# A change to a kernel

A Trainium2 kernel in Tile for eight cores. Each change is traced through the code before it is run; then its result is given, and at the end why.

## The inputs

From the reference program:

~~~python
D_MODEL = 2048
BATCH = 1
SEQ = 512
DEPTH = 2
CHUNK = 64
HEAD_DIM = 64
D_MIX = D_MODEL
A_HEADS = (D_MIX // 2) // HEAD_DIM
A_WIDTH = A_HEADS * HEAD_DIM
A_LEFT_CHUNKS = 8
A_BAND = (A_LEFT_CHUNKS + 1) * CHUNK
MAX_REL_DIST = 128
B_HEADS = (D_MIX - A_WIDTH) // HEAD_DIM
B_WIDTH = B_HEADS * HEAD_DIM
B_KV_HEADS = max(1, B_HEADS // 8)
B_KV_WIDTH = B_KV_HEADS * HEAD_DIM
B_WINDOW = 128
B_BAND_CHUNKS = max(1, B_WINDOW // CHUNK)
B_BAND = B_BAND_CHUNKS * CHUNK
ROPE_THETA = 10000.0
EPS = 1e-6
NEG = -1e30
COL_SIZES = [A_WIDTH, A_WIDTH, A_WIDTH, A_WIDTH, B_WIDTH, B_KV_WIDTH, B_KV_WIDTH, B_WIDTH]
D_IN = sum(COL_SIZES)
SPLITS = [int(v) for v in np.cumsum(COL_SIZES)[:-1]]
kernel_name = "hybrid_chunked_relbias_swa_sink_gated"
_drawn_inputs = setup_float32
def setup_float32(seed: int = 0) -> dict:
    key = jax.random.key(0)
    ks = jax.random.split(key, 8)
    x = jax.random.normal(ks[0], (BATCH, SEQ, D_MODEL), jnp.float32)
    norm_g = 1.0 + 0.02 * jax.random.normal(ks[1], (DEPTH, D_MODEL), jnp.float32)
    w_in = jax.random.normal(ks[2], (DEPTH, D_MODEL, D_IN), jnp.float32) * (D_MODEL ** -0.5)
    a_rel_bias = 0.1 * jax.random.normal(ks[3], (DEPTH, A_HEADS, 2 * MAX_REL_DIST + 1), jnp.float32)
    b_sinks = 0.5 * jax.random.normal(ks[4], (DEPTH, B_HEADS), jnp.float32)
    w_out = jax.random.normal(ks[5], (DEPTH, D_MIX, D_MODEL), jnp.float32) * (D_MIX ** -0.5)
    final_norm_g = 1.0 + 0.02 * jax.random.normal(ks[6], (D_MODEL,), jnp.float32)
    return {"x": x, "norm_g": norm_g, "w_in": w_in, "a_rel_bias": a_rel_bias,
            "b_sinks": b_sinks, "w_out": w_out, "final_norm_g": final_norm_g}
def setup_float32(seed=0):
    import zlib
    import numpy as np
    out = dict(_drawn_inputs(seed))
    spreads = {}
    factors = {'norm_g': 8.0, 'a_rel_bias': 8.0, 'b_sinks': 8.0, 'final_norm_g': 2.79}
    for name, (base, spread) in spreads.items():
        noise = np.random.default_rng([zlib.crc32(name.encode()), seed]).standard_normal(out[name].shape)
        drawn = base * np.exp(spread * noise) if base else spread * noise
        out[name] = __import__('jax').numpy.asarray(drawn.astype(out[name].dtype))
    for name, factor in factors.items():
        out[name] = (out[name] * factor).astype(out[name].dtype)
    return out
def setup_inputs():
    return {k: jnp.asarray(v).astype(jnp.bfloat16) for k, v in setup_float32(0).items()}
~~~

## The kernel

This version passes the check below.

~~~python
import numpy as np
import ml_dtypes
from concourse import mybir, bass
BF = mybir.dt.bfloat16
HF = mybir.dt.float16
F32 = mybir.dt.float32
I32 = mybir.dt.int32
OP = mybir.AluOpType
AF = mybir.ActivationFunctionType
AX = mybir.AxisListType
PE = mybir.EngineType.PE
D = 2048
S = 512
KT = 16
EPS = 1e-6
GROUPS = [list(range(8))]
C_I, C_J = 0, 128
F_R, F_COS, F_SIN = 0, 128, 640
F_W = 1152
WID = 258
class Sched:
    def __init__(self, now, slots):
        self.now, self.streams, self.events = now, [], {}
        self.slots = {k: [0.0] * n for k, n in slots.items()}
    def add(self, pri, gen):
        self.streams.append([pri, len(self.streams), 0.0, None, gen])
    def post(self, key, delay=0.0):
        self.events[key] = self.now + delay
    def rel(self, res, delay, n=1):
        self.slots[res] += [self.now + delay] * n
    def _ready(self, st):
        c = st[3]
        if c is None:
            return st[2]
        if c[0] == "need":
            return max(st[2], self.events[c[1]]) if c[1] in self.events else None
        free = sorted(self.slots[c[1]])
        return max(st[2], free[c[2] - 1]) if len(free) >= c[2] else None
    def run(self):
        while self.streams:
            best, soon = None, None
            for st in sorted(self.streams, key=lambda a: (a[0], a[1])):
                t = self._ready(st)
                if t is None:
                    continue
                if t <= self.now:
                    best = st
                    break
                soon = t if soon is None else min(soon, t)
            if best is None:
                assert soon is not None, [(a[0], a[3]) for a in self.streams]
                self.now = soon
                continue
            c = best[3]
            if c is not None and c[0] == "acq":
                self.slots[c[1]] = sorted(self.slots[c[1]])[c[2]:]
            best[3] = None
            v = next(best[4], None)
            if v is None:
                self.streams.remove(best)
            elif v[0] == "pe":
                self.now += v[1]
            elif v[0] == "wait":
                best[2] = self.now + v[1]
            elif v[0] == "at":
                best[2] = v[1]
            else:
                best[3] = v
def mm(n):
    return ("pe", n / 1.95)
def input_shard_spec():
    return {"w_out": (None, None, ("core_a", "core_b", "hbm"))}
def _consts():
    c = np.zeros((128, 256), np.float32)
    c[:, C_I:C_I + 128] = np.eye(128)
    c[:, C_J:C_J + 128] = np.eye(128)[::-1]
    f = np.zeros((128, F_W), np.float32)
    rot = np.zeros((64, 64), np.float32)
    for i in range(32):
        rot[i, i + 32] = -1.0
        rot[i + 32, i] = 1.0
    f[0:64, F_R:F_R + 64] = rot.T
    f[64:128, F_R + 64:F_R + 128] = rot.T
    inv = 1.0 / (10000.0 ** (np.arange(0, 64, 2, dtype=np.float32) / 64))
    ang = np.arange(S, dtype=np.float32)[None, :] * inv[:, None]
    f[:, F_COS:F_COS + S] = np.tile(np.cos(ang), (4, 1))
    f[:, F_SIN:F_SIN + S] = np.tile(np.sin(ang), (4, 1))
    return c.astype(ml_dtypes.bfloat16), f
def kernel(tc, ins, outs):
    nc = tc.nc
    x, norm_g, w_in = ins["x"], ins["norm_g"], ins["w_in"]
    relb, sinks, w_out, fg = ins["a_rel_bias"], ins["b_sinks"], ins["w_out"], ins["final_norm_g"]
    out = outs[0]
    pid = nc.sync.partition_id()
    pidv = nc.vector.partition_id()
    pidg = nc.gpsimd.partition_id()
    cb, cf = _consts()
    cdram = nc.inline_tensor(cb, name="consts_tbl")
    fdram = nc.inline_tensor(cf, name="consts_f32")
    edram = nc.dram_tensor("ext_bias", [4, 384], BF)
    with (
        tc.sbuf_pool(name="big", bufs=1) as big,
        tc.sbuf_pool(name="wk", bufs=2) as wk,
        tc.psum_pool(name="pp", bufs=1) as pp,
    ):
        cst = big.tile([128, 256], BF, name="cst")
        fst = big.tile([128, F_W], F32, name="fst")
        rot16 = big.tile([128, 128], HF, name="rot16")
        id16 = big.tile([128, 128], HF, name="id16")
        identf = big.tile([128, 128], F32, name="identf")
        ident, anti = cst[:, C_I:C_I + 128], cst[:, C_J:C_J + 128]
        xo = big.tile([128, 4, 256], BF, name="xo")
        W = [big.tile([128, KT, 768], BF, name=f"w{l}") for l in range(2)]
        KVP = [big.tile([128, KT, 128], BF, name=f"kvp{l}") for l in range(2)]
        WO = [big.tile([128, KT, 256], BF, name=f"wo{l}") for l in range(2)]
        graw = big.tile([16, 2, 128], BF, name="graw")
        xraw = [big.tile([128, 2064], BF, name=f"xraw{i}", tag=f"mg{i}") for i in range(2)]
        nc.scalar.dma_start(out=cst[:], in_=cdram[:, :])
        nc.scalar.dma_start(out=xraw[0][:, 0:D], in_=x[0, 0:128, :])
        nc.scalar.dma_start(out=graw[:, 0, :], in_=norm_g[0].rearrange("(t p) -> t p", p=128))
        def load_w(l, k0, n):
            src = w_in[l].rearrange("(k p) c -> p k c", p=128)
            a = src[:, k0:k0 + n, 0:5120].rearrange("p k (s c) -> p k s c", c=1024)
            made = []
            for k in range(n):
                made.append(nc.sync.dma_start(
                    out=W[l][:, k0 + k, 0:640].rearrange("p (s c) -> p s c", c=128),
                    in_=a[:, k, :, bass.ds(pid * 128, 128)]))
            made.append(nc.sync.dma_start(out=W[l][:, k0:k0 + n, 640:768],
                                          in_=src[:, k0:k0 + n, bass.ds(pid * 128 + 5376, 128)]))
            kvr = wk.tile([128, n, 256], BF, name="kvr", tag="kvr", bufs=4)
            made.append(nc.sync.dma_start(out=kvr[:], in_=src[:, k0:k0 + n, 5120:5376]))
            sel = kvr[:].rearrange("p k (s c) -> p k s c", s=2)
            eng, me = ((nc.vector, pidv), (nc.gpsimd, pidg))[l]
            eng.tensor_copy(
                KVP[l][:, k0:k0 + n, :].rearrange("p k (s c) -> p k s c", s=2),
                sel[:, :, :, bass.ds((me // 4) * 64, 64)])
            return made
        nc.sync.dma_start(out=graw[0:2, 1, :], in_=norm_g[1, bass.ds(pid * 256, 256)].rearrange("(t p) -> t p", p=128))
        nc.sync.dma_start(out=graw[2:4, 1, :], in_=norm_g[0, bass.ds(pid * 256, 256)].rearrange("(t p) -> t p", p=128))
        nc.sync.dma_start(out=xraw[1][:, 0:D], in_=x[0, 128:256, :])
        nc.sync.dma_start(out=xo[:], in_=x[0, :, bass.ds(pid * 256, 256)].rearrange("(b p) d -> p b d", p=128))
        rbt = big.tile([4, 257], BF, name="rbt")
        for l in range(2):
            nc.sync.dma_start(out=rbt[2 * l:2 * l + 2, :], in_=relb[l, bass.ds(pid * 2, 2), :])
        for k0 in range(0, 8, 2):
            load_w(0, k0, 2)
        for k0 in range(8, 16, 2):
            load_w(0, k0, 2)
        nc.sync.dma_start(out=fst[:], in_=fdram[:, :])
        onesq = big.tile([128, 128], BF, name="onesq")
        onesb = big.tile([128, 1], BF, name="onesb")
        nc.vector.memset(onesq[:], 1.0)
        nc.vector.memset(onesb[:], 1.0)
        nc.vector.tensor_copy(id16[:], ident)
        gT = big.tile([128, 20], F32, name="gT")
        gps = pp.tile([128, 20], BF, name="gps", tag="po", bufs=1)
        nc.tensor.transpose(gps[:, 0:16], graw[:, 0, :], cst[0:16, C_I:C_I + 16])
        nc.tensor.transpose(gps[:, 16:20], graw[0:4, 1, :], cst[0:4, C_I:C_I + 4])
        nc.vector.tensor_copy(gT[:], gps[:])
        nc.vector.tensor_copy(identf[:], ident)
        nc.vector.tensor_copy(rot16[:], fst[:, F_R:F_R + 128])
        ext = big.tile([4, 384], BF, name="ext")
        cneg = big.tile([4, 1], F32, name="cneg")
        Tb = big.tile([128, 2, 2, 256], BF, name="Tb")
        nc.vector.memset(ext[:], 0.0)
        nc.vector.tensor_copy(cneg[:], rbt[:, 256:257])
        nc.vector.tensor_scalar(ext[:, 0:256], rbt[:, 1:257], cneg[:], 8.0, OP.subtract, OP.mult)
        nc.scalar.dma_start(out=edram[:, :], in_=ext[:])
        nc.scalar.dma_start(out=Tb[:].rearrange("p l h q -> p (l h) q"),
                          in_=bass.AP(edram, 0, [[1, 128], [384, 4], [1, 256]]))
        nc.gpsimd.memset(Tb[0:64, :, :, 0:64], -1e30)
        skr = big.tile([128, 2], BF, name="skr")
        skf = big.tile([128, 2], F32, name="skf")
        sk8 = big.tile([128, 2], F32, name="sk8")
        for l in range(2):
            for h in range(2):
                nc.sync.dma_start(out=skr[h * 64:(h + 1) * 64, l:l + 1],
                                  in_=sinks[l:l + 1, bass.ds(pid * 2 + h, 1)].to_broadcast([64, 1]))
        nc.vector.tensor_copy(skf[:], skr[:])
        nc.vector.tensor_scalar(sk8[:], skr[:], 8.0, None, OP.mult)
        gfb = big.tile([128, 256], BF, name="gfb")
        nc.sync.dma_start(out=gfb[:], in_=fg[bass.ds(pid * 256, 256)].unsqueeze(0).to_broadcast([128, 256]))
        XG = [[big.tile([128, 8, WID], HF, name=f"xg{l}_{i}") for i in range(4)] for l in range(2)]
        MG = [[None] * 4, [None] * 4]
        QKH = [big.tile([128, 2, S], HF, name="qkh")] * 2
        QKL = big.tile([128, 2, S], HF, name="qkl")
        QB = [big.tile([128, 8, 2, 64], HF, name="qb")] * 2
        KB = [big.tile([128, S], HF, name="kb")] * 2
        QBL = big.tile([128, 8, 2, 64], HF, name="qbl")
        KBL = big.tile([128, S], HF, name="kbl")
        VT = [big.tile([128, S], HF, name="vt")] * 2
        RH = [big.tile([128, 2, S], HF, name="rh")] * 2
        VV = [big.tile([128, 4, 4, 128], HF, name=f"vv{l}") for l in range(2)]
        x1o = big.tile([128, 2, S], HF, name="x1o")
        for t in (QB[0][64:128, :, 1, :], QBL[64:128, :, 1, :], KB[0][64:128, :], KBL[64:128, :],
                  VV[0][:, :, :, 64:128], VV[1][:, :, :, 64:128]):
            nc.gpsimd.memset(t, 0.0)
        nstream = [0]
        def gather(dst, src, n=None):
            n = n or src.shape[1]
            dst, src = dst[:, :, 0:n], src[:, 0:n]
            nstream[0] += 1
            with tc.collective(replica_groups=GROUPS, shared_outs=[dst], sems=1, stream=f"g{nstream[0]}") as cc:
                (recv,) = cc.sems
                inc = cc.remote_dma_broadcast_einops(dst, src, remote_sem=recv, repeat="R p f -> S p R f")
                cc.wait_inc(recv, inc, acquire=[dst])
        mhalf = big.tile([128, 1], F32, name="mhalf")
        nc.gpsimd.memset(mhalf[:], -0.5)
        def rsqrt_mean(ss):
            v, y = (wk.tile([128, 1], F32, name=f"rs_{c}", tag=f"rs_{c}", bufs=4) for c in "vy")
            nc.gpsimd.tensor_scalar(v[:], ss, 1.0 / D, EPS, OP.mult, OP.add)
            nc.gpsimd.tensor_tensor(y[:], v[:], mhalf[:], OP.pow)
            return y
        def put_ss(pay, ss):
            v = pay[:, 256:258].bitcast(BF)
            nc.vector.tensor_copy(v[:, 0:1], ss)
            nc.vector.tensor_tensor(v[:, 1:2], ss, v[:, 0:1], OP.subtract)
        def sum_ss(g):
            ss = wk.tile([128, 1], F32, name="sstot", tag="sstot")
            nc.vector.tensor_reduce(ss[:], g[:, :, 256:258].bitcast(BF), axis=AX.XY, op=OP.add)
            return ss
        SS, RB, GT, FF = {}, {}, {}, {}
        sch = Sched(14000.0, {"s": 3, "pt": 2, "pj": 2, "po": 1})
        last = [None]
        def two(ap):
            return ap.rearrange("p (a t) -> p a t", a=2)
        def new_pay():
            return wk.tile([128, WID], HF, name="pay", tag="pay", bufs=4)
        def first_direct(i):
            h = XG[0][i]
            for half in range(2):
                tag = ("pt", "pt", "po", "pt")[2 * i + half]
                tp = pp.tile([128, 8, 128], BF, name="tp", tag=tag, bufs=1 if tag == "po" else 2)
                for j in range(8):
                    k = half * 8 + j
                    nc.tensor.transpose(tp[:, j, :], xraw[i][:, k * 128:(k + 1) * 128], ident)
                if i == 0 or half == 0:
                    nc.vector.tensor_tensor(
                        h[:, half * 4:half * 4 + 4, 0:256].rearrange("p r (a t) -> p r a t", a=2),
                        tp[:].rearrange("p (r a) t -> p r a t", a=2),
                        gT[:, half * 8:half * 8 + 8].rearrange("p (r a) -> p r a", a=2).unsqueeze(3)
                        .to_broadcast([128, 4, 2, 128]), OP.mult)
                else:
                    for j in range(8):
                        k = half * 8 + j
                        nc.scalar.activation(h[:, k // 2, (k % 2) * 128:(k % 2 + 1) * 128], tp[:, j, :], AF.Copy,
                                             scale=gT[:, k:k + 1])
        def first_ss(i):
            sc = wk.tile([128, D], BF, name="fin", tag="fin", bufs=3)
            SS[i] = wk.tile([128, 1], F32, name="ss0", tag="ss0")
            nc.scalar.activation(sc[:], xraw[i][:, 0:D], AF.Square, accum_out=SS[i][:])
        def first_pay(i):
            pay = new_pay()
            tp = pp.tile([128, 2, 128], BF, name="tp", tag="pt", bufs=2)
            for dt_ in range(2):
                nc.tensor.transpose(tp[:, dt_, :], xo[:, i, dt_ * 128:(dt_ + 1) * 128], ident)
            ss = wk.tile([128, 1], F32, name="ss1", tag="ss1")
            sc = wk.tile([128, 256], BF, name="sq2", tag="sq2", bufs=1)
            nc.scalar.activation(sc[:], xo[:, i, :], AF.Square, accum_out=ss[:])
            nc.vector.tensor_tensor(two(pay[:, 0:256]), tp[:],
                                    gT[:, 18:20].unsqueeze(2).to_broadcast([128, 2, 128]), OP.mult)
            put_ss(pay, ss[:])
            gather(XG[0][i], pay)
        SEG = {"aq": 0, "ak": 1, "av": 2, "ag": 3, "bq": 4, "bg": 5}
        ORDER = [("aq", 0, 0), ("ak", 0, 1), ("av", 0, 2), ("bq", 1, 0), ("kv", 1, 1), ("ag", 1, 2), ("bg", 1, 3)]
        def rstd(l, i):
            y = rsqrt_mean(SS[i][:] if l == 0 and i < 2 else sum_ss(XG[l][i])[:])
            yh = wk.tile([128, 1], BF, name="yh", tag="yh", bufs=4)
            yr = wk.tile([128, 2], F32, name="yr", tag="yr", bufs=4)
            nc.vector.tensor_copy(yh[:], y[:])
            nc.vector.tensor_copy(yr[:, 0:1], yh[:])
            nc.vector.tensor_tensor(yr[:, 1:2], y[:], yr[:, 0:1], OP.subtract)
            dg = wk.tile([128, 2, 128], BF, name=f"rdiag{l}{i}", tag="rdiag", bufs=4)
            for p in range(2):
                nc.vector.tensor_scalar(dg[:, p, :], ident, yr[:, p:p + 1], None, OP.mult)
            return dg
        def rb_mm(l, i, dg, ps):
            for p in range(2):
                nc.tensor.matmul(ps, onesq[:], dg[:, p, :], start=(p == 0), stop=(p == 1), skip_group_check=True)
            rb = wk.tile([128, 128], F32, name=f"rb{l}{i}", tag="rb", bufs=4)
            nc.scalar.copy(rb[:], ps)
            RB[l, i] = rb
            return mm(256)
        DG = {}
        def norm(l, i):
            yield ("need", ("xg", l, i))
            DG[l, i] = rstd(l, i)
            sch.post(("dg", l, i), 3500)
        def weight(l, k, c):
            return KVP[l][:, k, :] if c == "kv" else W[l][:, k, SEG[c] * 128:(SEG[c] + 1) * 128]
        def one(l, i, k, c, o, first):
            last[0] = nc.tensor.matmul(o, weight(l, k, c), XG[l][i][:, k // 2, (k % 2) * 128:(k % 2 + 1) * 128],
                                       start=first, stop=(k == KT - 1), skip_group_check=True)
            return mm(128)
        def proj_by_k(l, i, tag, nbuf):
            yield ("need", ("xg", l, i))
            yield ("acq", tag, 2)
            acc = [pp.tile([128, 4, 128], F32, name=f"acc{l}{i}", tag=tag, bufs=nbuf) for _ in range(2)]
            for k in range(KT):
                yield ("need", ("w", l, k))
                for c, b, slot in ORDER:
                    yield one(l, i, k, c, acc[b][:, slot, :], k == 0 and slot == 0)
                if k == 10:
                    yield ("need", ("dg", l, i))
                    yield ("acq", "po", 1)
                    ps = pp.tile([128, 128], F32, name=f"rbp{l}{i}", tag="po", bufs=1)
                    yield rb_mm(l, i, DG[l, i], ps[:])
                    sch.rel("po", 700)
            evac_qk(l, i, acc[0])
            evac_b(l, i, acc[1])
            evac_v(l, i, acc[0])
            evac_g(l, i, acc[1])
            sch.rel(tag, 3500, 2)
            sch.post(("qk", l, i), 2500)
            sch.post(("b", l, i), 2800)
            sch.post(("rest", l, i), 2800)
            sch.post(("g", l, i), 4000)
        GROUP = {"B": ["bq", "kv"], "A": ["aq", "ak", "av"], "G": ["ag", "bg"]}
        def bulk():
            for l, i, grp in [(0, 3, "B"), (0, 3, "A"), (0, 3, "G"), (1, 0, "B"), (1, 0, "A"),
                              (1, 1, "B"), (1, 1, "A"), (1, 0, "G"), (1, 2, "B"), (1, 2, "A"), (1, 1, "G"),
                              (1, 3, "B"), (1, 3, "A"), (1, 2, "G"), (1, 3, "G")]:
                yield ("need", ("xg", l, i))
                yield ("acq", "pj", 1)
                acc = pp.tile([128, 4, 128], F32, name=f"acc{grp}{l}{i}", tag="pj", bufs=2)
                for k in range(KT):
                    for n, c in enumerate(GROUP[grp]):
                        yield one(l, i, k, c, acc[:, n, :], k == 0 and n == 0)
                    if grp == "B" and k == 10:
                        yield ("need", ("dg", l, i))
                        yield ("acq", "pt", 1)
                        ps = pp.tile([128, 128], F32, name=f"rbp{l}{i}", tag="pt", bufs=2)
                        yield rb_mm(l, i, DG[l, i], ps[:])
                        sch.rel("pt", 700)
                if grp == "B":
                    if l == 1:
                        yield ("need", ("prep", 0, 3))
                    evac_b(l, i, acc)
                    sch.post(("b", l, i), 1900 if l == 0 else 800)
                elif grp == "A":
                    if l == 1:
                        yield ("need", ("sa", 0, 3))
                        yield ("need", ("prep", 0, 3))
                    evac_qk(l, i, acc)
                    evac_v(l, i, acc)
                    sch.post(("qk", l, i), 1900 if l == 0 else 800)
                    sch.post(("rest", l, i), 1900 if l == 0 else 1000)
                else:
                    evac_g(l, i, acc, 0)
                    sch.post(("g", l, i), 1500)
                sch.rel("pj", 1100)
            sch.post("bulk")
        def rb2(l, i):
            return RB[l, i][:].unsqueeze(1).to_broadcast([128, 2, 128])
        def evac_qk(l, i, a):
            sl = slice(i * 128, i * 128 + 128)
            if l == 0:
                f1 = wk.tile([128, 2, 128], F32, name=f"f1{l}{i}", tag="f1", bufs=2)
                nc.vector.tensor_tensor(f1[:], a[:, 0:2, :], rb2(l, i), OP.mult)
                nc.scalar.copy(QKH[0][:, :, sl], f1[:])
                nc.gpsimd.tensor_tensor(QKL[:, :, sl], f1[:], QKH[0][:, :, sl], OP.subtract)
            else:
                nc.vector.tensor_tensor(QKH[1][:, :, sl], a[:, 0:2, :], rb2(l, i), OP.mult)
        def evac_b(l, i, a):
            sl = slice(i * 128, i * 128 + 128)
            if l == 0:
                f2 = wk.tile([128, 2, 128], F32, name=f"f2{l}{i}", tag="f2", bufs=4)
                rl = wk.tile([128, 2, 128], HF, name=f"rl{l}{i}", tag="rl", bufs=4)
                nc.vector.tensor_tensor(f2[:], a[:, 0:2, :], rb2(l, i), OP.mult)
                nc.scalar.copy(RH[0][:, :, sl], f2[:])
                nc.gpsimd.tensor_tensor(rl[:], f2[:], RH[0][:, :, sl], OP.subtract)
                FF[i] = (f2, rl)
            else:
                nc.vector.tensor_tensor(RH[1][:, :, sl], a[:, 0:2, :], rb2(l, i), OP.mult)
        def evac_v(l, i, a):
            nc.vector.tensor_tensor(VT[l][:, i * 128:i * 128 + 128], a[:, 2, :], RB[l, i][:], OP.mult)
        def evac_g(l, i, a, o=2):
            gs = wk.tile([128, 2, 128], HF, name=f"gs{l}{i}", tag="gs", bufs=2)
            th = wk.tile([128, 2, 128], HF, name=f"th{l}{i}", tag="th", bufs=2)
            gt = wk.tile([128, 2, 128], HF, name=f"gt{l}{i}", tag="gt", bufs=4)
            nc.vector.scalar_tensor_tensor(gs[:], a[:, o:o + 2, :], 0.5, rb2(l, i), OP.mult, OP.mult)
            nc.scalar.activation(th[:], gs[:], AF.Tanh)
            nc.vector.scalar_tensor_tensor(gt[:], th[:], 1.0, gs[:], OP.add, OP.mult)
            GT[l, i] = gt
        def prep(l, i):
            yield ("need", ("b", l, i))
            if l == 1 and i == 0:
                yield ("need", ("sb", 0, 3))
            sl = slice(i * 128, i * 128 + 128)
            yield ("acq", "s", 1)
            rp = pp.tile([128, 2, 128], F32, name=f"rp{l}{i}", tag="s", bufs=3)
            nc.tensor.matmul(rp[:], rot16[:], RH[l][:, :, sl], start=True, stop=(l == 1))
            yield mm(256)
            if l == 0:
                nc.tensor.matmul(rp[:], rot16[:], FF[i][1][:], start=False, stop=True)
                yield mm(256)
            cos = fst[:, F_COS + i * 128:F_COS + i * 128 + 128].unsqueeze(1).to_broadcast([128, 2, 128])
            sin = fst[:, F_SIN + i * 128:F_SIN + i * 128 + 128].unsqueeze(1).to_broadcast([128, 2, 128])
            ta = wk.tile([128, 2, 128], F32, name=f"ta{l}{i}", tag="ta", bufs=2)
            tb_ = wk.tile([128, 2, 128], F32, name=f"tb_{l}{i}", tag="tb_", bufs=2)
            raw = FF[i][0][:] if l == 0 else RH[1][:, :, sl]
            nc.gpsimd.tensor_tensor(ta[:], raw, cos, OP.mult)
            nc.vector.tensor_tensor(tb_[:], rp[:], sin, OP.mult)
            nc.vector.tensor_tensor(ta[:], ta[:], tb_[:], OP.add)
            cs = slice(2 * i, 2 * i + 2)
            qf = ta[:, 0, :].rearrange("p (c q) -> p c q", q=64)
            nc.scalar.copy(QB[l][:, cs, 0, :], qf)
            nc.scalar.copy(KB[l][0:64, sl], ta[0:64, 1, :])
            if l == 0:
                nc.vector.tensor_tensor(QBL[:, cs, 0, :], qf, QB[0][:, cs, 0, :], OP.subtract)
                nc.gpsimd.tensor_tensor(KBL[0:64, sl], ta[0:64, 1, :], KB[0][0:64, sl], OP.subtract)
                nc.vector.tensor_copy(QBL[0:64, cs, 1, :], QBL[64:128, cs, 0, :])
            nc.vector.tensor_copy(QB[l][0:64, cs, 1, :], QB[l][64:128, cs, 0, :])
            sch.rel("s", 2800)
            sch.post(("rope", l, i), 4000 if l == 0 else 3000)
            yield ("need", ("rest", l, i))
            if i:
                yield ("need", ("prep", l, i - 1))
            yield ("acq", "pt", 1)
            vp = pp.tile([128, 256], F32, name=f"vp{l}{i}", tag="pt", bufs=2)
            tb = i * 128
            te = max(tb - 64, 0)
            nc.tensor.matmul(vp[:, 0:128], VT[l][:, tb:tb + 128], id16[:], start=True, stop=True, skip_group_check=True)
            for n, t in enumerate((tb, te)):
                nc.tensor.matmul(vp[:, 128 + n * 64:192 + n * 64], RH[l][:, 1, t:t + 128], id16[:, 64:128],
                                 start=True, stop=True, skip_group_check=True)
            nc.scalar.copy(VV[l][:, i, :, 0:64], vp[:].rearrange("p (s d) -> p s d", d=64))
            sch.rel("pt", 700)
            sch.post(("prep", l, i), 900)
            yield mm(256)
        PT = {}
        def attn_a(l, i):
            if i:
                yield ("need", ("sa", l, i - 1))
                yield ("need", ("qk", l, i - 1))
            yield ("need", ("qk", l, i))
            if i >= 2:
                yield ("need", ("ta", l, i - 2))
            n = (i + 1) * 128
            q0 = i * 128
            nt = 2
            yield ("acq", "s", nt)
            s = [pp.tile([128, n], F32, name=f"s2{l}{i}", tag="s", bufs=3)[:] for h in range(2)]
            P = wk.tile([128, 2, 512], HF, name="P", tag="PA", bufs=2)
            prods = [(QKH[l], QKH[l])] + ([(QKL, QKH[l]), (QKH[l], QKL)] if l == 0 else [])
            mx = wk.tile([128, 2], F32, name="mx", tag="mx")
            nm = wk.tile([128, 2], F32, name="nm", tag="nm")
            sm = wk.tile([128, 2], F32, name="sm", tag="sm")
            r = wk.tile([128, 2], F32, name="r", tag="r")
            for h in range(2):
                nc.tensor.matmul(s[h][:, q0:n], Tb[:, l, h, 0:128], anti, start=True, stop=False,
                                 skip_group_check=True)
                if i:
                    nc.tensor.matmul(s[h][:, q0 - 128:q0], Tb[:, l, h, 128:256], anti, start=False, stop=False,
                                     skip_group_check=True)
            yield mm(512)
            for h in range(2):
                hs = slice(h * 64, (h + 1) * 64)
                for j, (qa, ka) in enumerate(prods):
                    nc.tensor.matmul(s[h], qa[hs, 0, q0:q0 + 128], ka[hs, 1, 0:n],
                                     start=False, stop=(j == len(prods) - 1), skip_group_check=True)
                nc.vector.tensor_reduce(mx[:, h:h + 1], s[h], axis=AX.X, op=OP.max)
                nc.vector.tensor_scalar(nm[:, h:h + 1], mx[:, h:h + 1], -0.125, None, OP.mult)
                nc.scalar.activation(P[:, h, 0:n], s[h], AF.Exp, bias=nm[:, h:h + 1], scale=0.125,
                                     accum_out=sm[:, h:h + 1])
            for h in range(2):
                nc.vector.reciprocal(r[:, h:h + 1], sm[:, h:h + 1])
                nc.vector.tensor_scalar(P[:, h, 0:n], P[:, h, 0:n], r[:, h:h + 1], None, OP.mult)
            yield mm(2 * n * len(prods))
            sch.rel("s", 3200 + 3 * n, nt)
            sch.post(("sa", l, i))
            yield ("wait", (4500 + 4 * n) if l == 0 else (2700 + 3 * n))
            if i:
                yield ("need", ("ta", l, i - 1))
            if i >= 2:
                yield ("need", ("v", l, i - 2))
            yield ("acq", "pt", 1)
            pt = pp.tile([128, 2, i + 1, 128], HF, name=f"pt{l}{i}", tag="pt", bufs=2)
            pts = wk.tile([128, 2, 4, 128], HF, name=f"ptsa{l}{i}", tag="ptsa", bufs=2)
            for h in range(2):
                for j in range(i + 1):
                    nc.tensor.transpose(pt[:, h, j, :], P[:, h, j * 128:(j + 1) * 128], id16[:])
            nc.vector.tensor_copy(pts[:, 0, 0:i + 1, :], pt[:, 0])
            nc.scalar.copy(pts[:, 1, 0:i + 1, :], pt[:, 1])
            yield mm(256 * (i + 1))
            sch.rel("pt", 1200)
            PT["a", l, i] = pts
            sch.post(("ta", l, i))
            sch.post(("pa", l, i), 1300)
        def attn_b(l, i):
            yield ("need", ("rope", l, i))
            if i:
                yield ("need", ("rope", l, i - 1))
                yield ("need", ("sb", l, i - 1))
            if i >= 2:
                yield ("need", ("tb", l, i - 2))
            yield ("acq", "s", 1)
            s = pp.tile([128, 2, 128], F32, name=f"sb{l}{i}", tag="s", bufs=3)
            P = wk.tile([128, 2, 128], HF, name="P", tag="PB", bufs=2)
            prods = [(QB[l], KB[l])] + ([(QBL, KB[l]), (QB[l], KBL)] if l == 0 else [])
            for c in range(2):
                cc = 2 * i + c
                wins = [(0, (cc - 1) * 64, 128)] if cc else [(0, 0, 64), (64, 0, 64)]
                for (o, k0, n) in wins:
                    for j, (qa, ka) in enumerate(prods):
                        nc.tensor.matmul(s[:, c, o:o + n], qa[:, cc, :, :].rearrange("p h q -> p (h q)"),
                                         ka[:, k0:k0 + n], start=(j == 0), stop=(j == len(prods) - 1),
                                         skip_group_check=True)
                        yield mm(n)
            mx = wk.tile([128, 2], F32, name="mxb", tag="mxb")
            nm = wk.tile([128, 2], F32, name="nmb", tag="nmb")
            sm = wk.tile([128, 2], F32, name="smb", tag="smb")
            es = wk.tile([128, 2], F32, name="esb", tag="esb")
            r = wk.tile([128, 2], F32, name="rb_", tag="rb_")
            nc.vector.tensor_reduce(mx[:], s[:], axis=AX.X, op=OP.max)
            nc.vector.tensor_scalar(nm[:], mx[:], sk8[:, l:l + 1], -0.125, OP.max, OP.mult)
            nc.scalar.activation(es[:], nm[:], AF.Exp, bias=skf[:, l:l + 1])
            for c in range(2):
                n = 128 if 2 * i + c else 64
                nc.scalar.activation(P[:, c, 0:n], s[:, c, 0:n], AF.Exp, bias=nm[:, c:c + 1], scale=0.125,
                                     accum_out=sm[:, c:c + 1])
            nc.vector.tensor_tensor(sm[:], sm[:], es[:], OP.add)
            nc.vector.reciprocal(r[:], sm[:])
            for c in range(2):
                n = 128 if 2 * i + c else 64
                nc.vector.tensor_scalar(P[:, c, 0:n], P[:, c, 0:n], r[:, c:c + 1], None, OP.mult)
            sch.rel("s", 2800)
            sch.post(("sb", l, i))
            yield ("wait", 5000 if l == 0 else 3600)
            if i:
                yield ("need", ("tb", l, i - 1))
            if i >= 2:
                yield ("need", ("v", l, i - 2))
            yield ("acq", "pt", 1)
            pt = pp.tile([128, 2, 128], HF, name=f"ptb{l}{i}", tag="pt", bufs=2)
            pts = wk.tile([128, 2, 128], HF, name=f"ptsb{l}{i}", tag="ptsb", bufs=2)
            for c in range(2):
                n = 128 if 2 * i + c else 64
                nc.tensor.transpose(pt[0:n, c, :], P[:, c, 0:n], id16[:])
            if i == 0:
                nc.vector.tensor_copy(pts[0:64, 0, :], pt[0:64, 0, :])
                nc.vector.tensor_copy(pts[:, 1, :], pt[:, 1, :])
            else:
                nc.vector.tensor_copy(pts[:], pt[:])
            sch.rel("pt", 700)
            PT["b", l, i] = pts
            sch.post(("tb", l, i))
            sch.post(("pb", l, i), 1200)
            yield mm(256)
        def attn_v(l, i):
            yield ("need", ("pa", l, i))
            yield ("need", ("pb", l, i))
            yield ("need", ("prep", l, i))
            yield ("need", ("g", l, i))
            if i:
                yield ("need", ("v", l, i - 1))
            yield ("acq", "pt", 1)
            y = pp.tile([128, 2, 128], F32, name=f"y{l}{i}", tag="pt", bufs=2)
            pa, pb = PT["a", l, i], PT["b", l, i]
            vv = VV[l][:].rearrange("p j s d -> p j (s d)")
            for h in range(2):
                for j in range(i + 1):
                    nc.tensor.matmul(y[:, 0, :], vv[:, j, h * 64:h * 64 + 128], pa[:, h, j, :],
                                     start=(h == 0 and j == 0), stop=(h == 1 and j == i), skip_group_check=True)
            for c in range(2):
                cc = 2 * i + c
                n = 128 if cc else 64
                col = 256 if cc % 2 or cc == 0 else 384
                for h in range(2):
                    nc.tensor.matmul(y[:, 1, c * 64:(c + 1) * 64], vv[0:n, i, col - h * 64:col - h * 64 + 128],
                                     pb[0:n, c, h * 64:(h + 1) * 64], start=(h == 0), stop=(h == 1),
                                     skip_group_check=True)
            pay = new_pay()
            nc.vector.tensor_tensor(two(pay[:, 0:256]), y[:], GT[l, i][:], OP.mult)
            MG[l][i] = big.tile([128, 8, WID], HF, name=f"mg{l}_{i}", tag=f"mg{i}" if l == 0 else f"xg0_{i}")
            gather(MG[l][i], pay, 256)
            yield mm((i + 1) * 256 + 256)
            sch.rel("pt", 700)
            sch.post(("v", l, i))
            sch.post(("mg", l, i), 5200)
        def outproj1(i):
            yield ("need", ("mg", 0, i))
            mix = MG[0][i]
            sl = slice(i * 128, i * 128 + 128)
            yield ("acq", "po", 1)
            po = pp.tile([128, 2, 128], F32, name=f"po_{i}x", tag="po", bufs=1)
            for dt_ in range(2):
                nc.tensor.matmul(po[:, dt_, :], xo[:, i, dt_ * 128:(dt_ + 1) * 128], ident,
                                 start=(dt_ == 0), stop=False, skip_group_check=True)
                yield mm(128)
            for r in range(8):
                for ab in range(2):
                    for dt_ in range(2):
                        nc.tensor.matmul(po[:, dt_, :], WO[0][:, ab * 8 + r, dt_ * 128:(dt_ + 1) * 128],
                                         mix[:, r, ab * 128:(ab + 1) * 128], start=False,
                                         stop=(r == 7 and ab == 1), skip_group_check=True)
                        yield mm(128)
            pay = new_pay()
            sq = wk.tile([128, 2, 128], BF, name="sq", tag="sq", bufs=1)
            nc.scalar.activation(sq[:], po[:], AF.Square)
            nc.vector.tensor_tensor(two(pay[:, 0:256]), po[:],
                                    gT[:, 16:18].unsqueeze(2).to_broadcast([128, 2, 128]), OP.mult)
            nc.scalar.copy(x1o[:, :, sl], po[:])
            sch.rel("po", 2200)
            yield ("wait", 1700)
            yield ("acq", "pt", 1)
            ps = pp.tile([128, 1], F32, name=f"ssp_{i}x", tag="pt", bufs=2)
            for dt_ in range(2):
                nc.tensor.matmul(ps[:], sq[:, dt_, :], onesb[:], start=(dt_ == 0), stop=(dt_ == 1),
                                 skip_group_check=True)
            put_ss(pay, ps[:])
            gather(XG[1][i], pay)
            sch.rel("pt", 600)
            yield mm(100)
            sch.post(("xg", 1, i), 5500)
        def outproj2(i):
            yield ("need", ("mg", 1, i))
            mix = MG[1][i]
            yield ("need", "bulk")
            yield ("acq", "pj", 1)
            po = pp.tile([128, 256], F32, name=f"po2_{i}x", tag="pj", bufs=2)
            for dt_ in range(2):
                nc.tensor.matmul(po[:, dt_ * 128:(dt_ + 1) * 128], x1o[:, dt_, i * 128:(i + 1) * 128], id16[:],
                                 start=(dt_ == 0), stop=False, skip_group_check=True)
                yield mm(128)
            for r in range(8):
                for ab in range(2):
                    nc.tensor.matmul(po[:], mix[:, r, ab * 128:(ab + 1) * 128], WO[1][:, ab * 8 + r, :],
                                     start=False, stop=(r == 7 and ab == 1), skip_group_check=True)
                    yield mm(256)
            pay = new_pay()
            sq = wk.tile([128, 256], BF, name="sq2", tag="sq2", bufs=1)
            ss = wk.tile([128, 1], F32, name="ss2", tag="ss2")
            nc.scalar.activation(sq[:], po[:], AF.Square, accum_out=ss[:])
            nc.vector.tensor_tensor(pay[:, 0:256], po[:], gfb[:], OP.mult)
            put_ss(pay, ss[:])
            sch.rel("pj", 1800)
            g = big.tile([128, 8, WID], HF, name=f"fg{i}", tag=f"mg{i}")
            gather(g, pay)
            FG[i] = g
            sch.post(("fg", i), 5500)
        FG = {}
        def finish(i):
            yield ("need", ("fg", i))
            g = FG[i]
            y = rsqrt_mean(sum_ss(g)[:])
            o = wk.tile([128, D], BF, name="fin", tag="fin", bufs=3)
            for e in range(2):
                nc.vector.tensor_scalar(o[:, e * 1024:(e + 1) * 1024].rearrange("p (r c) -> p r c", r=4),
                                        g[:, 4 * e:4 * e + 4, 0:256], y[:], None, OP.mult)
            nc.sync.dma_start(out=out[0, i * 128:(i + 1) * 128, :], in_=o[:])
        def hold(dmas):
            for d in dmas:
                tc.add_manual_dep(d.ins, last[0].ins.name,
                                  mybir.DependencyInfo(mybir.DependencyClass.Sync, mybir.DependencyReason.DATA),
                                  reason="paced weight load")
        def later_loads():
            t = 36000
            for k0 in range(0, 16, 2):
                yield ("at", t)
                hold(load_w(1, k0, 2))
                t += 2900
                if k0 == 4:
                    yield ("at", t)
                    hold([nc.sync.dma_start(out=WO[0][:], in_=w_out[0].rearrange("(k p) c -> p k c", p=128))])
                    t += 3500
            yield ("need", ("prep", 1, 0))
            hold([nc.sync.dma_start(out=WO[1][:], in_=w_out[1].rearrange("(k p) c -> p k c", p=128))])
        with tc.manual_schedule(engines={PE}):
            first_direct(0)
            first_direct(1)
            for i in range(2, 4):
                first_pay(i)
            for i in range(2):
                first_ss(i)
            for k in range(KT):
                sch.events["w", 0, k] = 17000 + 2700 * (k // 2)
                sch.events["w", 1, k] = 0
            for i in range(4):
                sch.events["xg", 0, i] = (16000, 18000, 27500, 29000)[i]
            for l in range(2):
                for i in range(4):
                    sch.add(10 * l + i, prep(l, i))
                    sch.add(10 * l + i, attn_v(l, i))
                    sch.add(10 * l + i, attn_a(l, i))
                    sch.add(10 * l + i, attn_b(l, i))
                    sch.add(100 + 200 * l + i, (outproj1, outproj2)[l](i))
            for i, (tag, nbuf) in enumerate([("s", 3), ("pt", 2), ("pj", 2)]):
                sch.add(50 + i, proj_by_k(0, i, tag, nbuf))
            sch.add(200, bulk())
            for i in range(4):
                sch.add(400 + i, finish(i))
                for l in range(2):
                    sch.add(-1, norm(l, i))
            sch.add(-1, later_loads())
            sch.run()
~~~

## The check

Each version is built for the chip and then run in the instruction-level simulator with its race detector on. The run must end, and the outputs must be finite and agree with the reference within bounds. A version can fail by a data race, a semaphore race, a deadlock, NaN or inf, wrong values, a read of memory that it has not written, or a refusal by the build. The simulator fills memory that was never written with NaN and refuses most reads of bytes that still belong to an earlier tile. Tile gives a tile its slot at its first write; tiles of one tag take their slots in the order in which the code first writes them, while other ready work may be reordered; a deadlock over slots is found when the kernel is built.

## Change 1, to the kernel above

~~~diff
--- before.py
+++ after.py
@@ -136,16 +136,17 @@
                 KVP[l][:, k0:k0 + n, :].rearrange("p k (s c) -> p k s c", s=2),
                 sel[:, :, :, bass.ds((me // 4) * 64, 64)])
             return made
+        load_w(0, 0, 2)
+        nc.sync.dma_start(out=xraw[1][:, 0:D], in_=x[0, 128:256, :])
+        load_w(0, 2, 2)
         nc.sync.dma_start(out=graw[0:2, 1, :], in_=norm_g[1, bass.ds(pid * 256, 256)].rearrange("(t p) -> t p", p=128))
         nc.sync.dma_start(out=graw[2:4, 1, :], in_=norm_g[0, bass.ds(pid * 256, 256)].rearrange("(t p) -> t p", p=128))
-        nc.sync.dma_start(out=xraw[1][:, 0:D], in_=x[0, 128:256, :])
-        nc.sync.dma_start(out=xo[:], in_=x[0, :, bass.ds(pid * 256, 256)].rearrange("(b p) d -> p b d", p=128))
         rbt = big.tile([4, 257], BF, name="rbt")
         for l in range(2):
             nc.sync.dma_start(out=rbt[2 * l:2 * l + 2, :], in_=relb[l, bass.ds(pid * 2, 2), :])
-        for k0 in range(0, 8, 2):
-            load_w(0, k0, 2)
-        for k0 in range(8, 16, 2):
+        load_w(0, 4, 2)
+        nc.sync.dma_start(out=xo[:], in_=x[0, :, bass.ds(pid * 256, 256)].rearrange("(b p) d -> p b d", p=128))
+        for k0 in range(6, 16, 2):
             load_w(0, k0, 2)
         nc.sync.dma_start(out=fst[:], in_=fdram[:, :])
         onesq = big.tile([128, 128], BF, name="onesq")
@@ -153,10 +154,10 @@
         nc.vector.memset(onesq[:], 1.0)
         nc.vector.memset(onesb[:], 1.0)
         nc.vector.tensor_copy(id16[:], ident)
-        gT = big.tile([128, 20], F32, name="gT")
-        gps = pp.tile([128, 20], BF, name="gps", tag="po", bufs=1)
-        nc.tensor.transpose(gps[:, 0:16], graw[:, 0, :], cst[0:16, C_I:C_I + 16])
-        nc.tensor.transpose(gps[:, 16:20], graw[0:4, 1, :], cst[0:4, C_I:C_I + 4])
+        gT = big.tile([128, 16], F32, name="gT")
+        gO = big.tile([128, 4], F32, name="gO")
+        gps = pp.tile([128, 16], BF, name="gps", tag="po", bufs=1)
+        nc.tensor.transpose(gps[:], graw[:, 0, :], cst[0:16, C_I:C_I + 16])
         nc.vector.tensor_copy(gT[:], gps[:])
         nc.vector.tensor_copy(identf[:], ident)
         nc.vector.tensor_copy(rot16[:], fst[:, F_R:F_R + 128])
@@ -251,17 +252,26 @@
             SS[i] = wk.tile([128, 1], F32, name="ss0", tag="ss0")
             nc.scalar.activation(sc[:], xraw[i][:, 0:D], AF.Square, accum_out=SS[i][:])
         def first_pay(i):
+            yield ("need", ("w", 0, 6 + 2 * (i - 2)))
+            yield ("acq", "po", 1)
+            if i == 2:
+                gps = pp.tile([128, 4], BF, name="gps", tag="po", bufs=1)
+                nc.tensor.transpose(gps[:], graw[0:4, 1, :], cst[0:4, C_I:C_I + 4])
+                nc.vector.tensor_copy(gO[:], gps[:])
             pay = new_pay()
-            tp = pp.tile([128, 2, 128], BF, name="tp", tag="pt", bufs=2)
+            tp = pp.tile([128, 2, 128], BF, name="tp", tag="po", bufs=1)
             for dt_ in range(2):
                 nc.tensor.transpose(tp[:, dt_, :], xo[:, i, dt_ * 128:(dt_ + 1) * 128], ident)
             ss = wk.tile([128, 1], F32, name="ss1", tag="ss1")
             sc = wk.tile([128, 256], BF, name="sq2", tag="sq2", bufs=1)
             nc.scalar.activation(sc[:], xo[:, i, :], AF.Square, accum_out=ss[:])
             nc.vector.tensor_tensor(two(pay[:, 0:256]), tp[:],
-                                    gT[:, 18:20].unsqueeze(2).to_broadcast([128, 2, 128]), OP.mult)
+                                    gO[:, 2:4].unsqueeze(2).to_broadcast([128, 2, 128]), OP.mult)
             put_ss(pay, ss[:])
             gather(XG[0][i], pay)
+            yield mm(300)
+            sch.rel("po", 800)
+            sch.post(("xg", 0, i), 8500)
         SEG = {"aq": 0, "ak": 1, "av": 2, "ag": 3, "bq": 4, "bg": 5}
         ORDER = [("aq", 0, 0), ("ak", 0, 1), ("av", 0, 2), ("bq", 1, 0), ("kv", 1, 1), ("ag", 1, 2), ("bg", 1, 3)]
         def rstd(l, i):
@@ -318,13 +328,14 @@
             sch.post(("g", l, i), 4000)
         GROUP = {"B": ["bq", "kv"], "A": ["aq", "ak", "av"], "G": ["ag", "bg"]}
         def bulk():
-            for l, i, grp in [(0, 3, "B"), (0, 3, "A"), (0, 3, "G"), (1, 0, "B"), (1, 0, "A"),
+            for l, i, grp in [(0, 2, "B"), (0, 2, "A"), (0, 2, "G"), (0, 3, "B"), (0, 3, "A"), (0, 3, "G"), (1, 0, "B"), (1, 0, "A"),
                               (1, 1, "B"), (1, 1, "A"), (1, 0, "G"), (1, 2, "B"), (1, 2, "A"), (1, 1, "G"),
                               (1, 3, "B"), (1, 3, "A"), (1, 2, "G"), (1, 3, "G")]:
                 yield ("need", ("xg", l, i))
                 yield ("acq", "pj", 1)
                 acc = pp.tile([128, 4, 128], F32, name=f"acc{grp}{l}{i}", tag="pj", bufs=2)
                 for k in range(KT):
+                    yield ("need", ("w", l, k))
                     for n, c in enumerate(GROUP[grp]):
                         yield one(l, i, k, c, acc[:, n, :], k == 0 and n == 0)
                     if grp == "B" and k == 10:
@@ -381,7 +392,7 @@
             gt = wk.tile([128, 2, 128], HF, name=f"gt{l}{i}", tag="gt", bufs=4)
             nc.vector.scalar_tensor_tensor(gs[:], a[:, o:o + 2, :], 0.5, rb2(l, i), OP.mult, OP.mult)
             nc.scalar.activation(th[:], gs[:], AF.Tanh)
-            nc.vector.scalar_tensor_tensor(gt[:], th[:], 1.0, gs[:], OP.add, OP.mult)
+            nc.gpsimd.scalar_tensor_tensor(gt[:], th[:], 1.0, gs[:], OP.add, OP.mult)
             GT[l, i] = gt
         def prep(l, i):
             yield ("need", ("b", l, i))
@@ -600,7 +611,7 @@
             sq = wk.tile([128, 2, 128], BF, name="sq", tag="sq", bufs=1)
             nc.scalar.activation(sq[:], po[:], AF.Square)
             nc.vector.tensor_tensor(two(pay[:, 0:256]), po[:],
-                                    gT[:, 16:18].unsqueeze(2).to_broadcast([128, 2, 128]), OP.mult)
+                                    gO[:, 0:2].unsqueeze(2).to_broadcast([128, 2, 128]), OP.mult)
             nc.scalar.copy(x1o[:, :, sl], po[:])
             sch.rel("po", 2200)
             yield ("wait", 1700)
@@ -670,15 +681,14 @@
         with tc.manual_schedule(engines={PE}):
             first_direct(0)
             first_direct(1)
-            for i in range(2, 4):
-                first_pay(i)
             for i in range(2):
                 first_ss(i)
+                sch.add(20 + i, first_pay(2 + i))
             for k in range(KT):
-                sch.events["w", 0, k] = 17000 + 2700 * (k // 2)
+                sch.events["w", 0, k] = 16900 + 2560 * (k // 2) + (1550 if k >= 2 else 0) + (800 if k >= 6 else 0)
                 sch.events["w", 1, k] = 0
-            for i in range(4):
-                sch.events["xg", 0, i] = (16000, 18000, 27500, 29000)[i]
+            for i in range(2):
+                sch.events["xg", 0, i] = (15500, 19000)[i]
             for l in range(2):
                 for i in range(4):
                     sch.add(10 * l + i, prep(l, i))
@@ -686,7 +696,7 @@
                     sch.add(10 * l + i, attn_a(l, i))
                     sch.add(10 * l + i, attn_b(l, i))
                     sch.add(100 + 200 * l + i, (outproj1, outproj2)[l](i))
-            for i, (tag, nbuf) in enumerate([("s", 3), ("pt", 2), ("pj", 2)]):
+            for i, (tag, nbuf) in enumerate([("s", 3), ("pt", 2)]):
                 sch.add(50 + i, proj_by_k(0, i, tag, nbuf))
             sch.add(200, bulk())
             for i in range(4):
~~~

### Trace

1. The diff, hunk by hunk.
   - Load order: `load_w(0, 0, 2)`, `xraw[1]`, `load_w(0, 2, 2)`, `graw`, `rbt`, `load_w(0, 4, 2)`, `xo`, then `load_w` for k0 = 6 to 14. Touches the sync queue and tag `kvr`.
   - `gT` shrinks to [128,16]; new `gO` [128,4]; `gps` becomes [128,16] with one transpose.
   - `first_pay` becomes a generator: acquires `po`, writes `gO` on i == 2, moves its `tp` from `pt` to `po`, posts ("xg",0,i).
   - `bulk` gains (0,2) B, A, G and a need on ("w", l, k).
   - `evac_g`: the last operation moves from Vector to GpSimd.
   - `outproj1` reads `gO[:, 0:2]`.
   - Driver: generators are added at priority 20 and 21, new `w` times, only ("xg",0,0) and ("xg",0,1) preset.
   - `proj_by_k` for i = 2 is dropped.

2. Load order. Does a moved DMA leave a reader without its bytes, or block the sync queue behind a slot? All loads l = 0 still cover k0 = 0, 2, 4, then `range(6, 16, 2)` = 6, 8, 10, 12, 14: eight calls and 16 k rows. `kvr` has 4 buffers; the fifth allocation is at k0 = 8 and needs the Vector copy of k0 = 0, which depends only on its own DMA. `xo`, `graw`, `rbt` and `xraw[1]` are all issued before that fifth load. The dependencies come from the tiles, and each moved load still comes before its readers in code, so a later DMA only delays a reader. No cycle here.

3. `gO` against `gT`. Who writes each column before it is read? `graw[0:2, 1, :]` holds layer 1's slice and `graw[2:4, 1, :]` layer 0's. `nc.tensor.transpose(gps[:], graw[0:4, 1, :], cst[0:4, C_I:C_I + 4])` gives columns 0:2 for layer 1 and 2:4 for layer 0. `first_pay` reads `gO[:, 2:4]`, `outproj1` reads `gO[:, 0:2]`: the same meanings as the old 18:20 and 16:18. Remaining `gT` readers are `half * 8:half * 8 + 8` (at most 16) and `gT[:, k:k + 1]` with k up to 15; both fit 16. The bf16 transposes write 16 and 4 columns, unit step and even counts, so the pairwise word writes described in the Trainium skill's PSUM page land correctly.

4. Is `gO` written before i == 3 or `outproj1` is traced? `first_pay(2)` needs ("w",0,6) = 16900 + 2560·3 + 1550 + 800 = 26930; `first_pay(3)` needs ("w",0,8) = 16900 + 10240 + 2350 = 29490 and has lower priority. `outproj1(0)` needs ("mg",0,0), which follows a whole attention. The write comes first in code, and the tile dependency orders the engines.

5. Tag `po`, one buffer. Order of first writes: `gps` [128,16], `tp` of `first_direct(1)` half 0, then `gps` [128,4], `tp` for 2, `tp` for 3, `rbp00`, `rbp01`, then outproj1's. Can `gps` and `tp` in one acquire lock up? The transposes of `tp` come after the `gps` transpose on the tensor engine and wait for the Vector copy into `gO`; that copy needs only `gps`. `tp` is drained by the Vector multiply, which needs `gO` and `pay`. `pay` has 4 buffers and these are its first two. Nothing in that chain waits for a later matmul. The scheduler's single slot for `po` is returned by `sch.rel("po", 800)`; the proj acquire at k == 10 comes near w10 = 16900 + 12800 + 2350 = 32050. The chain closes.

6. Driver events. Is any need never posted? ("xg",0,2) and ("xg",0,3) are posted only at the end of `first_pay`, after `gather(XG[0][i], pay)` is traced, so `norm(0,2)` and `bulk` read `XG[0][2]` after its write in code. Post times are about 26930 + 150 + 8500, near 35600, and near 38100. ("w",1,k) is 0 and ("w",0,k) exists for all 16, so the new need in `bulk` is met; w15 is 16900 + 17920 + 2350 = 37170.

7. Slots among streams. `proj_by_k(0,0)` takes two of `s`, `proj_by_k(0,1)` both `pt`; they end just after 37170. `bulk` at (0,2) B holds one `pj` and asks for `pt` at k == 10. Could it wait for ever? The holder of `pt` needs only `w`, `dg` and `po`, none of them from `bulk`, so it releases. Other `pt` users acquire once their needs are posted, and release after a fixed delay. No cyclic holding.

8. `bulk` for (0,2): trip one is B, two slots; start only at k == 0, n == 0, which clears the bank's bits, so slot 1's first matmul overwrites. `evac_b` sets `FF[2]` and posts ("b",0,2); A makes `evac_qk` and `evac_v` and posts ("qk",0,2) and ("rest",0,2); G uses `evac_g(l, i, acc, 0)` and posts ("g",0,2). Those are exactly the four posts that the dropped `proj_by_k(0,2)` gave. A middle trip (1,0,"B") still needs ("prep",0,3) before overwriting `RH`. The last, (1,3,"G"), is unchanged. `rb` and `gt` rotate in the order 0,0; 0,1; 0,2; 0,3; 1,0 as before, and the fifth `gt` waits for `attn_v(0,0)`, which is earlier in code.

9. GpSimd `scalar_tensor_tensor(gt, th, 1.0, gs, ...)`. Operands are all SBUF fp16 tiles in `wk`, so the no-PSUM rule is kept. `th` comes from ScalarE and `gs` from Vector; Tile gives the waits, and each core reads its own partitions. The value is the same (1 + tanh)·gs. The Trainium skill does not say that GpSimd lacks this instruction, nor that it has it; this remains the one unproved legality.

10. `later_loads` holds DMAs on `last[0]`. At 36000 `last[0]` is already set by a projection matmul. That matmul may depend on the gather of `XG[0][2]`, which depends on `xo`, issued well before; no load held here feeds it. `first_ss` keeps its own `fin` and `ss0` buffers, and SBUF growth is the alignment of 16 bytes.

11. Weighing. The riskiest new access is the pair of `po` tiles within one acquire; it closes through `nc.vector.tensor_copy(gO[:], gps[:])`, which depends on nothing later. The residual risk is a build refusal of the GpSimd operation. The forecast is a pass.

Verdict before the run: it passes the check (chance of passing: 82 in 100).

### Result

The version was refused by the build.

~~~text
ValueError: I-640: Engine Pool is invalid for TensorScalarPtr instruction. Must be DVE. A scalar_tensor_tensor runs only on the Vector engine (DVE), and the compiler refuses the program. Use nc.vector.scalar_tensor_tensor
~~~

## Trying a fix

The build refuses a `TensorScalarPtr` instruction on Pool, and says that a `scalar_tensor_tensor` runs only on the Vector engine. The line at fault is the one that change 1 rewrote in `evac_g`: `nc.gpsimd.scalar_tensor_tensor(gt[:], th[:], 1.0, gs[:], OP.add, OP.mult)`. Step 9 left its legality open, and step 11 called it the residual risk. No other printed line calls this operation on GpSimd. A repair has to form (1 + th)·gs and keep that work off Vector, as the change intended. GpSimd already runs `tensor_scalar` with immediates in `rsqrt_mean` and `tensor_tensor` in `evac_qk`, so the fused operation can be split into those two, on the same SBUF tiles. Going back to `nc.vector` would also build, but would undo the move.

~~~diff
--- before.py
+++ after.py
@@ -393,5 +393,6 @@
             nc.vector.scalar_tensor_tensor(gs[:], a[:, o:o + 2, :], 0.5, rb2(l, i), OP.mult, OP.mult)
             nc.scalar.activation(th[:], gs[:], AF.Tanh)
-            nc.gpsimd.scalar_tensor_tensor(gt[:], th[:], 1.0, gs[:], OP.add, OP.mult)
+            nc.gpsimd.tensor_scalar(th[:], th[:], 1.0, None, OP.add)
+            nc.gpsimd.tensor_tensor(gt[:], th[:], gs[:], OP.mult)
             GT[l, i] = gt
         def prep(l, i):
~~~

Both operations have counterparts on GpSimd that already build, and Tile orders the in-place addition after the Tanh and before the product. No tile or slot is added. The sum is now rounded once more, to fp16, a relative error of at most about 2^-11; near th = -1 the subtraction is exact. The remaining risk is a fault in the load order or the `po` chain that the refusal hid; the traced dependencies show none. Chance of passing: 86 in 100.

The patched version passed the check.

The run confirms that Pool takes the addition and the product as two instructions, and that the values stay in bounds; the patched version was not run on a chip. The patch cures the fault for the check and keeps the gate's last step on GpSimd. It gives up the fused form: one more Pool instruction, and one more rounding to fp16 in `th`.

## Why change 1 failed

The deciding rule comes from the message: a `scalar_tensor_tensor` runs only on the Vector engine, and the build refuses one placed on Pool. That all operands of the gate's last operation are SBUF tiles of `wk` therefore does not help. Before the change the line stood under `nc.vector`, which protected it.

On a chip. The build refuses this version, so no program exists and nothing reaches a chip.

The trace in hindsight. Step 9 raised the deciding question and did not settle it: it tested memory, waits and value, and left the instruction's existence on Pool as "the one unproved legality". Step 11 went wrong: it forecast a pass and called the `po` pair the riskiest new access. The printed code gave a warning: both `scalar_tensor_tensor` calls of the passing kernel are on `nc.vector`, while its GpSimd lines use `tensor_tensor`, `tensor_scalar`, `tensor_copy` and `memset`. That is a warning and no proof; the builder's rule was needed to be certain.

A smaller slip: step 10 calls the SBUF growth 16 bytes of alignment. `gT` falls from 80 to 64 bytes per partition and `gO` adds 16; with tiles padded to 32 bytes per partition both versions come to 96, so these tiles add no growth.

The order of `po` writes in step 5 holds: the needs of `first_pay` are met at 26930 and 29490, before the k == 10 acquires can come at 32050, and `first_pay` has the better priority. The patched version keeps that order and passed.

To carry over. When a change moves an instruction to another engine, check that the engine accepts that very instruction, not only that it reaches the operands' memory; `scalar_tensor_tensor` is accepted on the Vector engine only, and a move to GpSimd has to split it into operations that GpSimd takes.
